# A change to a kernel

A Trainium2 kernel in raw Bass. Each change is traced through the code before it is run; then its result is given, and at the end why.

## The inputs

From the reference program:

~~~python
D_MODEL = 2048
BATCH = 1
SEQ = 256
DEPTH = 1
GMLP_CHUNK = 128
GMLP_GROUPS = 4
GMLP_GROUP_DIM = 128
GMLP_WIDTH = GMLP_GROUPS * GMLP_GROUP_DIM
DN_HEADS = 8
DN_HEAD_DIM = 128
DN_WIDTH = DN_HEADS * DN_HEAD_DIM
DN_CONV = 4
DN_CHUNK = 64
XA_HEADS = 4
XA_HEAD_DIM = 128
XA_WIDTH = XA_HEADS * XA_HEAD_DIM
N_MEM = 256
MIX_WIDTH = GMLP_WIDTH + DN_WIDTH + XA_WIDTH
EPS = 1e-6
SEG_WIDTHS = (GMLP_WIDTH, GMLP_WIDTH, GMLP_WIDTH,
              DN_WIDTH, DN_WIDTH, DN_WIDTH, DN_WIDTH, DN_HEADS, DN_HEADS,
              XA_WIDTH, XA_WIDTH)
IN_WIDTH = sum(SEG_WIDTHS)
SPLIT_POINTS = tuple(sum(SEG_WIDTHS[:i + 1]) for i in range(len(SEG_WIDTHS) - 1))
CHUNK = 64
Q_BLOCK = 2 * CHUNK
HEAD_DIM = 128
SB_HEADS = 8
FOX_HEADS = 8
SB_WIDTH = SB_HEADS * HEAD_DIM
FOX_WIDTH = FOX_HEADS * HEAD_DIM
IN_SPLITS = [SB_WIDTH, SB_WIDTH, SB_WIDTH,
             FOX_WIDTH, FOX_WIDTH, FOX_WIDTH,
             FOX_HEADS,
             D_MODEL, D_MODEL]
PEER_HEADS = 8
def setup_inputs(seed=0):
    out = dict(first_inputs(seed))
    for name, value in second_inputs(seed + 1).items():
        if name != "x":
            out[name + "_2"] = value
    return out
def setup_inputs(seed=0):
    import zlib
    import numpy as np
    out = dict(_drawn_inputs(seed))
    spreads = {}
    factors = {'mem_norm_g': 4.917,
     'norm_mix_gain_2': 2.681,
     'norm_final_gain_2': 7.358,
     'norm_ffn_gain_2': 4.768}
    for name, (base, spread) in spreads.items():
        noise = np.random.default_rng([zlib.crc32(name.encode()), seed]).standard_normal(out[name].shape)
        drawn = base * np.exp(spread * noise) if base else spread * noise
        out[name] = __import__('jax').numpy.asarray(drawn.astype(out[name].dtype))
    for name, factor in factors.items():
        out[name] = (out[name] * factor).astype(out[name].dtype)
    return out
~~~

## The kernel

This version passes the check below. Parts that the changes do not touch are left out, as marked.

~~~python
import concourse.bass as bass
from concourse import mybir
from concourse.alu_op_type import AluOpType as ALU
from contextlib import ExitStack
F32 = mybir.dt.float32
F32R = mybir.dt.float32r
U32 = mybir.dt.uint32
BF16 = mybir.dt.bfloat16
ACT = mybir.ActivationFunctionType
AX = mybir.AxisListType.X
P = 128
D = 2048
KT = D // P
S = 256
TT = S // P
EPS = 1e-6
SCALE = float(P) ** -0.5
# ... lines 18 to 20 left out
XA_HEADS = 4
GROUPS = 4
CHUNK = 64
CHUNKS = S // CHUNK
LEVELS = 6
TAPS = 4
TOPK = 16
RING = 4
HALF = KT // 2
ONEHOTS = 16
# ... lines 31 to 36 left out
U_KV = 0
U_IN = U_KV + KV_UNITS
# ... lines 39 to 46 left out
IDENT, ONES, TRI_LE, TRI_LT, TRI_GT, C64_LE, C64_GT, IOTA, LEVEL0 = range(9)
NCONST = LEVEL0 + LEVELS
# ... lines 49 to 52 left out
def shape_constants():
# ... lines 54 to 56 left out
    rows = [a == b, a >= 0 * b, a <= b, a < b, a > b, same & (a <= b), same & (a > b), 0 * a + b]
    for lev in range(LEVELS):
# ... lines 59 to 84 left out
def program(nc, ap, out, g_dram):
    ctx = ExitStack()
    with ctx:
        base = [16512]
        def at(name, shape, off, dt=F32):
            return nc.alloc_sbuf_tensor_at(name, shape, dt, offset=off)
# ... lines 91 to 95 left out
        def sem(name):
            return ctx.enter_context(nc.semaphore(name))
        K = 1024
        raw = at("raw", [P, RING, KT, P], take(32 * K))
        X = at("X", [P, KT, S], take(16 * K))
        o_T = take(16 * K)
        T16 = at("T16", [P, KT, S], o_T)
        o_hi, o_lo = take(16 * K), take(16 * K)
# ... lines 104 to 109 left out
        cst = at("cst", [P, NCONST, P], take(NCONST * 512))
        gains = at("gains", [P, 6, KT], take(6 * KT * 4))
        cw = at("cw", [P, 24, TAPS], take(24 * TAPS * 4))
        wab_hi = at("wab_hi", [P, KT, 24], take(KT * 24 * 4), F32R)
        wab_lo = at("wab_lo", [P, KT, 24], take(KT * 24 * 4), F32R)
        small = at("small", [P, 48], take(192))
        rstd = at("rstd", [P, S], take(S * 4))
        o_A = base[0]
        assert all((o - o_whi) % 1024 == 1024 - 64 for o in (o_T, o_hi, o_lo, o_A))
        A = lambda k: o_A + int(k * K)
        def c(n):
            return cst[:, n, :]
        ab_bias, a_log, f_bias, eps = small[:, 16:32], small[:, 32:40], small[:, 40:48], small[:, 9:10]
        ident = c(IDENT)
        ones = c(ONES)
        mixed = at("mixed", [P, KT, S], A(0))
        qkv = at("qkv", [P, 24, S], A(16))
        cq = at("cq", [P, XA_HEADS, S], A(40))
        gv = at("gv", [P, GROUPS, S], A(44))
# ... lines 129 to 135 stand in the diff
        mem_lo = at("mem_lo", [P, KT, S], A(48), F32R)
        wab = at("wab", [P, KT, 24], A(64.5))
        rstd_x = at("rstd_x", [P, S], A(66))
# ... lines 139 to 151 left out
        vt = at("vt", [P, GROUPS, TT, P], o_T)
        vsq = at("vsq", [P, GROUPS, S], o_T + 4 * K)
        mean = at("mean", [P, S], o_T + 8 * K)
        wst = at("wst", [P, GROUPS, P], o_T + 10 * K)
# ... lines 156 to 167 stand in the diff
        odn = at("odn", [P, 8, S], o_lo)
# ... lines 169 to 175 stand in the diff
        gbt = at("gbt", [P, TT, 2, 8], sm + 128)
# ... lines 177 to 184 stand in the diff
        decay = at("decay", [P, 8], sm + 832 + 2 * K)
        qk_sq = at("qk_sq", [P, 8, S], o_T)
        qk_rs = at("qk_rs", [P, 8, S], o_T + 8 * K)
        qa = at("qa", [P, 8, S], o_T)
# ... lines 189 to 231 left out
        banks = ctx.enter_context(nc.psum_tensor("banks", [P, 8, 512], F32))
        unit_ps = banks[:, 0:2, :]
        ps = banks[:, 2:8, :]
        psf = ps.rearrange("p b n -> p (b n)")
# ... lines 236 to 240 left out
        ps_a = banks[:, 4:8, :].rearrange("p b n -> p (b n)")
        ps_b = banks[:, 0:4, :].rearrange("p b n -> p (b n)")
        raw_in = [sem(f"raw_in{r}") for r in range(RING)]
        hi_ready, lo_ready, pe_half = sem("hi_ready"), sem("lo_ready"), sem("pe_half")
        evac = [sem("evac0"), sem("evac1")]
# ... lines 246 to 250 left out
        conv_used, beat = sem("conv_used"), sem("beat")
        signals = {}
        def sg(name):
            if name not in signals:
                signals[name] = sem(name)
            return signals[name]
# ... lines 257 to 259 left out
        GH = HEADS // 2
        SCORES = GH * 3 * P
        at_banks = [psf[:, g * SCORES:(g + 1) * SCORES] for g in range(2)]
        FORGET = 5 * 512
# ... lines 264 to 269 stand in the diff
            return two[:, 0, :], two[:, 1, :]
        block = ctx.enter_context(nc.Block())
        @block.sync
        def _(sp):
# ... lines 274 to 276 left out
            def load(src, u0, i, j):
# ... lines 278 to 281 left out
                sp.dma_start(raw[:, j, :, :].rearrange("p k m -> p (k m)"),
                             src[bass.ds(n, 1)].rearrange("a p n -> p (a n)")).then_inc(raw_in[j], 16)
# ... lines 284 to 317 left out
        def _(pool):
            def lower(u0, u1):
                with pool.Fori(u0 // RING, u1 // RING) as i:
                    for j in range(RING):
                        for h in range(2):
                            s = (2 * j + h) % 4
                            pool.wait_ge(hi_ready, i * 8 + (2 * j + h + 1))
                            pool.tensor_tensor(wlo[:, s, :, :], raw[:, j, h * HALF:(h + 1) * HALF, :],
                                               whi[:, s, :, :].bitcast(F32), ALU.subtract).then_inc(lo_ready, 1)
# ... lines 327 to 333 stand in the diff
            step = Chain(act, a_chain)
            def conv_half(i, u0, d, h):
                j = d % RING
                if h == 0:
                    act.wait_ge(raw_in[j], i * 16 + 16 * ((u0 + d) // RING + 1))
                lead = i * 8 + (2 * (u0 + d) + h - 3)
                if not (isinstance(i, int) and lead <= 0):
                    act.wait_ge(pe_half, lead)
                act.activation(whi[:, (2 * j + h) % 4, :, :], raw[:, j, h * HALF:(h + 1) * HALF, :],
                               ACT.Copy).then_inc(hi_ready, 1)
            def conv_unit(i, u0, d):
                for h in range(2):
                    conv_half(i, u0, d, h)
            def segment(u0, n, body=None, first=False, after=None):
                def run(i):
                    for j in range(RING):
                        if u0 + j + 1 < U_END or not isinstance(i, int):
                            conv_unit(i, u0, j + 1)
                        if body:
                            body(i, j, u0)
                        if after and j in after:
                            after[j]()
                if after is not None:
                    assert n == RING
                    return run(0)
                if body and not first:
                    return evicted_segment(u0, n, body)
                if first:
                    run(0)
                with act.Fori(1 if first else 0, n // RING) as i:
                    run(i)
# ... lines 365 to 444 left out
            cz = mixed[:, 12:16, :]
# ... lines 446 to 452 left out
            act.activation(gbt[:, :, 1, :], gbt[:, :, 1, :], ACT.Sigmoid).then_inc(sg("beta"), 1)
# ... lines 454 to 460 left out
            def centred_squares():
                act.wait_ge(sg("ln_centred"), 1)
                act.activation(vsq[:], gv[:], ACT.Square).then_inc(sg("ln_sq"), 1)
            segment(U_IN + 24, 4, into(mixed[:, 8:12, :], ACT.Silu), after={1: centred_squares})
            def exp_sums():
                act.wait_ge(sg("gcol_in"), 1)
                act.activation(ecol[:], gcol[:], ACT.Exp).then_inc(sg("ecol"), 1)
            def layer_std():
                act.wait_ge(sg("ln_sqsum"), 1)
                rsqrt_of(rstd[:], psf[:, 1536:1536 + S], GROUPS * P).then_inc(sg("ln_std"), 1)
# ... lines 471 to 523 stand in the diff
                rsqrt_of(odn_rs[:, :, cols], scan_ss.rearrange("p (h n) -> p h n", h=8), P).then_inc(sg("odn_rs"), 1)
            for cch in range(CHUNKS):
                pr = slice(CHUNK * (cch % 2), CHUNK * (cch % 2) + CHUNK)
# ... lines 527 to 567 left out
            def forget_weights(g, t):
                act.wait_ge(sg("fx_max"), g + 1)
                for n in range(t * GH, (t + 1) * GH):
                    src = za_g[g][:, n * P:(n + 1) * P] if n < GH else za_g[g][:, GH * P + (n - GH) * S:GH * P + (n - GH + 1) * S]
                    col = slice(2 * GH * g + n, 2 * GH * g + n + 1)
# ... lines 573 to 685 left out
        def _(dve):
# ... lines 687 to 714 left out
            def normed_unit(u0, u, dst, by, scale=None):
# ... lines 716 to 719 left out
                else:
                    ins = dve.scalar_tensor_tensor(dst, src, scale, by[:], ALU.mult, ALU.mult)
                ins.then_inc(evac[u % 2], 1)
            def segment(u0, n, body):
                with dve.Fori(0, n // RING) as i:
                    for j in range(RING):
                        dve.wait_ge(pe_half, i * 8 + (2 * (u0 + j) + 2))
                        body(i, j).then_inc(evac[j % 2], 1)
            def blk(t, i, j):
                return t[:, bass.ds(i * RING + j, 1), :]
            def into(dst, scale=None):
                def body(i, j):
                    src = unit_ps[:, j % 2:j % 2 + 1, 0:S]
# ... lines 733 to 736 left out
            def tile_sum(dst, src, done=None):
                ins = dve.tensor_reduce(dst, src.rearrange("p k n -> p n k"), AX, ALU.add)
# ... lines 739 to 776 left out
            f3 = lambda t: t[:].rearrange("p a n -> p (a n)")
# ... lines 778 to 783 left out
            dve.scalar_tensor_tensor(g_, g_, -1.0, decay[:].unsqueeze(1).broadcast_to([P, TT, 8]), ALU.mult, ALU.mult).then_inc(sg("g_col"), 1)
            dve.wait_ge(sg("xa_exp"), 8)
            step(dve.reciprocal(rs[:, 0:8], rs[:, 0:8]))
            dve.tensor_tensor(xa_p[:], xa_p[:], rs[:, 0:8].unsqueeze(2).broadcast_to([P, 8, S]), ALU.mult).then_inc(sg("xa_norm"), 1)
# ... lines 788 to 790 left out
            dve.tensor_tensor(mixed[:, 12:16, :].rearrange("p h n -> p (h n)"), psf[:, 0:1024],
                              mixed[:, 12:16, :].rearrange("p h n -> p (h n)"), ALU.mult).then_inc(sg("xa_done"), 1)
            dve.wait_ge(sg("ln_sum"), 1)
            step(dve.tensor_scalar(mean[:], psf[:, 1024:1024 + S], 1.0 / (GROUPS * P), None, ALU.mult))
            dve.tensor_tensor(gv[:], gv[:], mean[:].unsqueeze(1).broadcast_to([P, GROUPS, S]), ALU.subtract).then_inc(sg("ln_centred"), 1)
            dve.wait_ge(tab_ld, 32)
            dve.tensor_tensor(wst[:], wst[:], c(TRI_LE).unsqueeze(1).broadcast_to([P, GROUPS, P]), ALU.mult).then_inc(sg("ws_masked"), 1)
            dve.wait_ge(sg("gsum_mm"), 1)
# ... lines 799 to 888 stand in the diff
                dve.wait_ge(sg("odn_rs"), cch + 1)
                step(dve.scalar_tensor_tensor(o, o, small[:, 0:1], odn_rs[:, :, cols], ALU.mult, ALU.mult))
                dve.tensor_tensor(gate, gate, o, ALU.mult).then_inc(sg("mixed_done"), 1)
            dve.wait_ge(sg("egl"), 1)
# ... lines 893 to 898 stand in the diff
                dve.tensor_copy(vn[cch % 2][pr, 0:4, :].rearrange("p h n -> p (h n)"), val[cch // 2][pr, 0:512]).then_inc(sg("vnew"), 1)
                for h4 in range(0, 8, 4) if cch < CHUNKS - 1 else ():
                    dve.wait_ge(sg("ds_mm"), 2 * cch + h4 // 4 + 1)
# ... lines 902 to 905 left out
                    for h in range(h4, h4 + 4):
                        ins = dve.scalar_tensor_tensor(st[(cch + 1) % 2][:, h, :], st[cch % 2][:, h, :], egl[:, h, cch:cch + 1],
                                                       scan_ds[:, h * P:(h + 1) * P], ALU.mult, ALU.add)
                    ins.then_inc(sg("state"), 1)
                dve.wait_ge(sg("o_mm"), cch + 1)
                dve.tensor_copy(odn[:, :, cch * CHUNK:(cch + 1) * CHUNK], scan_o.rearrange("p (h n) -> p h n", h=8)).then_inc(sg("o_out"), 1)
# ... lines 912 to 1212 left out
        def _(pe):
            def mm(o, lhsT, rhs, start=True, stop=True, **k):
                return nc.tensor.matmul(o, lhsT, rhs, start=start, stop=stop, **k)
# ... lines 1216 to 1271 left out
            def unit(u, hi=xhi, lo=xlo, fresh=None, between=None):
                unit_body(u - u % 2, u % 2, hi, lo, u // 2, False, fresh, between)
            def segment(u0, n, paired=False, hi=xhi, lo=xlo, fresh=None, between=None):
                for j in range(2):
                    unit_body(u0, j, hi, lo, u0 // 2, paired, fresh if j == 0 or paired else None, between if j == 0 else None, j == 1 and u0 + 1 in PAUSED)
                with pe.Fori(1, n // 2) as i:
                    for j in range(2):
                        unit_body(i * 2 + u0, j, hi, lo, i + u0 // 2, paired)
# ... lines 1280 to 1297 left out
            def tr(o, i, idn=None):
                return nc.tensor.transpose(o, i, ident if idn is None else idn)
# ... lines 1300 to 1353 left out
            pe.wait_ge(evac[0], (U_IN + 20) // 2)
            pe.wait_ge(evac[1], (U_IN + 20) // 2)
# ... lines 1356 to 1365 left out
            for t in range(TT):
                for x, m in enumerate((C64_LE, C64_GT)):
                    z = mm(psf[:, 768 + (2 * t + x) * 8:768 + (2 * t + x + 1) * 8], c(m), gbt[:, t, 0, :])
            z.then_inc(sg("gsum_mm"), 1)
            pe.wait_ge(sg("ln_sq"), 1)
# ... lines 1371 to 1447 stand in the diff
                        pe.wait_ge(sg("inv_upd"), lev * 4 + (g - 1))
                    for n in range(4 * g, 4 * g + 4):
                        mm(pq(g)[0][:, (n % 4) * P:(n % 4 + 1) * P], qt[:, n, :], xt[:, n, :])
# ... lines 1451 to 1457 stand in the diff
            def clear(bank, rows=slice(0, P)):
                zeros = vn[0][CHUNK:CHUNK + 1, 0:2, :].rearrange("p h n -> p (h n)").bitcast(BF16)
                mm(bank[rows], zeros[:, 0:rows.stop - rows.start], zeros, True, False)
# ... lines 1461 to 1466 stand in the diff
                        clear(val[t][:, b * 512:(b + 1) * 512], rows_)
            for t, rows_ in ((1, halves[1]), (1, halves[0]), (0, halves[1]), (0, halves[0])):
                first_chunk = t == 0 and rows_ == halves[0]
# ... lines 1470 to 1476 stand in the diff
                    pe.wait_ge(sg("odn_rs"), cch)
                mm(scan_ss, ones, odn_sq[:, :, cch * CHUNK:(cch + 1) * CHUNK]).then_inc(sg("odn_ss"), 1)
            pe.wait_ge(sg("q_decayed"), 1)
            o = lambda h: scan_o[:, h * CHUNK:(h + 1) * CHUNK]
            for cch in range(CHUNKS):
                t, po = cch // 2, CHUNK * (cch % 2)
                pr = slice(po, po + CHUNK)
                if cch:
                    for h in range(8):
                        if h % 4 == 0:
                            pe.wait_ge(sg("state"), 2 * (cch - 1) + h // 4 + 1)
                        z = mm(val[t][pr, h * P:(h + 1) * P], kcd[:, 2 * h + t, pr], st[cch % 2][:, h, :], False, last(h))
                    z.then_inc(sg("vnew_mm"), 1)
# ... lines 1490 to 1496 stand in the diff
                if cch < CHUNKS - 1:
                    for h in range(8):
                        z = mm(scan_ds[:, h * P:(h + 1) * P], kd[:, 2 * h + t, :], vn[cch % 2][:, h, :])
# ... lines 1500 to 1522 left out
            def values_by_token(v, g):
                for n in range(2 * GH):
                    z = tr(at_banks[g][:, n * P:(n + 1) * P], v[:, GH * g + n // 2, (n % 2) * P:(n % 2 + 1) * P])
                z.then_inc(sg("vt_mm"), 1)
# ... lines 1527 to 1533 left out
            def logits(g):
                b = at_banks[g]
                for h in range(GH):
                    for t, o, n in ((0, b[:, h * P:(h + 1) * P], P), (1, b[:, GH * P + h * S:GH * P + (h + 1) * S], S)):
                        sl = slice(t * P, (t + 1) * P)
# ... lines 1539 to 1550 left out
            def units(u0, u1):
                for u in range(u0, u1):
                    unit(U_IN2 + u)
# ... lines 1554 to 1661 left out
def kernel(**inputs):
# ... lines 1663 to 1665 left out
    def units(w):
        k, n = w.shape
        return w.reshape(k // P, P, n // P, P).transpose(2, 1, 0, 3).reshape(n // P, P, k)
# ... lines 1669 to 1676 left out
    u, v, z, dq, dk, dv, dz, da, db, cq, cz = (seg(i) for i in range(11))
    w2 = x["w_in_2"][0]
    cuts2 = np.cumsum([0] + [1024] * 6 + [8, 2048, 2048])
    qa, ka, va, qb, kb, vb, fl, ga, gb = (w2[:, cuts2[i]:cuts2[i + 1]] for i in range(9))
# ... lines 1681 to 1684 left out
    small = np.stack([x["dn_dt_bias"][0], np.zeros(8, np.float32), x["dn_a_log"][0], x["b_forget_2"][0]])
    arrays = {
        "mem": features(x["mem"][0]),
        "x": features(x["x"][0]),
# ... lines 1689 to 1695 stand in the diff
        "gmlp_ln": np.concatenate([column(x["gmlp_ln_g"][0]), column(x["gmlp_ln_b"][0])], 1),
        "ws": x["gmlp_ws"][0].transpose(2, 0, 1),
# ... lines 1698 to 1704 stand in the diff
        "w_out2": units(x["w_out_2"][0]),
        "w_q": units(x["w_query_2"][0]),
        "w_exp": np.concatenate([(up if kind == "up" else down)[e] for kind, e in ORDER]),
# ... lines 1708 to 1712 left out
    g_dram = nc.dram_tensor("gates", (16, P, P * 16), F32, kind="Internal").ap()
# ... lines 1714 to 1717 left out
~~~

## The check

Each version is built for the chip and then run in the instruction-level simulator with its race detector on. The run must end, and the outputs must be finite and agree with the reference within bounds. A version can fail by a data race, a semaphore race, a deadlock, NaN or inf, wrong values, a read of memory that it has not written, or a refusal by the build. The simulator fills memory that was never written with NaN and refuses most reads of bytes that still belong to an earlier tile.

## Change 1, to the kernel above

~~~diff
--- before.py
+++ after.py
@@ -129,7 +129,6 @@
         gz = at("gz", [P, GROUPS, S], A(48))
         mk = at("mk", [P, XA_HEADS, S], A(20))
         mvt = at("mvt", [P, TT, XA_HEADS, P], A(56))
-        ycv = at("ycv", [P, 2, S], A(62.25))
         mem_in = at("mem_in", [P, KT, S], A(16))
         mem_sq = at("mem_sq", [P, KT, S], A(0))
         mem_hi = at("mem_hi", [P, KT, S], A(32), F32R)
@@ -156,12 +155,13 @@
         bs_rows = at("bs_rows", [P, GROUPS, P], o_T + 12 * K)
         kbg = at("kbg", [P, 16, P], o_hi)
         kd = at("kd", [P, 16, P], o_hi + 8 * K)
-        at_ = at("at_", [P, 16, P], o_lo)
+        at_ = at("at_", [P, 16, P], o_T)
         ait = at("ait", [P, 16, P], o_lo + 8 * K)
-        pt = at("pt", [P, 16, P], o_T)
+        pt = at("pt", [P, 16, P], o_lo)
         qt = at("qt", [P, 16, P], o_T + 8 * K)
         dec = at("dec", [P, 16, P], A(40))
-        xt = at("xt", [P, 16, P], A(56))
+        xt = at("xt", [P, 16, P], A(40))
+        lev_a = at("lev_a", [P, 16, P], A(56))
         expr = at("expr", [P, 8, S], A(48))
         st = [at("st0", [P, 8, P], A(48)), at("st1", [P, 8, P], A(56))]
         vn = [at("vn0", [P, 8, P], A(52)), at("vn1", [P, 8, P], A(60))]
@@ -169,7 +169,7 @@
         odn_sq = at("odn_sq", [P, 8, S], o_T)
         odn_rs = at("odn_rs", [P, 8, S], A(40))
         vb = at("vb", [P, 16, P], A(32))
-        kcd = at("kcd", [P, 16, P], A(24))
+        kcd = at("kcd", [P, 16, P], A(16))
         sm = A(64.5)
         nx = at("nx", [P, 16], sm)
         rs = at("rs", [P, 16], sm + 64)
@@ -177,8 +177,9 @@
         gcol = at("gcol", [P, TT, 2, 8], sm + 256)
         ecol = at("ecol", [P, TT, 2, 8], sm + 384)
         bex = at("bex", [P, TT, 8], sm + 512)
-        gc8 = at("gc8", [8, S], sm + 640)
-        bt8 = at("bt8", [8, S], sm + 640 + K)
+        gc8 = at("gc8", [8, S], A(52))
+        bt8 = at("bt8", [8, S], A(53))
+        ycv = at("ycv", [P, 2, S], sm + 640)
         ab16 = at("ab16", [16, S], sm + 640)
         egl = at("egl", [P, 8, CHUNKS], sm + 640 + 2 * K)
         splus = at("splus", [P, TT, 8], sm + 768 + 2 * K)
@@ -264,6 +265,8 @@
         za_g = [za[:].rearrange("p h n -> p (h n)")[:, g * SCORES:(g + 1) * SCORES] for g in range(2)]
         zb_g = [zb[:].rearrange("p h n -> p (h n)")[:, g * SCORES:(g + 1) * SCORES] for g in range(2)]
         val = (banks[:, 6:8, :].rearrange("p b n -> p (b n)"), banks[:, 0:2, :].rearrange("p b n -> p (b n)"))
+        pair_ps = val
+        row_dram = [g_dram[0, n:n + 1, :] for n in range(2)]
         scan_o, scan_ds, scan_ss = banks[:, 2, :], banks[:, 3:5, :].rearrange("p b n -> p (b n)"), banks[:, 5, :]
         def pq(g):
             two = banks[:, 6:8, :] if g % 2 == 0 else banks[:, 0:2, :]
@@ -327,7 +330,7 @@
             lower(0, U_OUT)
             pool.wait_ge(sg("exp_row"), 1)
             pool.wait_ge(sg("qk"), 1)
-            pool.tensor_tensor(qkv[:, 0:8, :], qkv[:, 0:8, :], expr[:], ALU.mult).then_inc(sg("q_decayed"), 1)
+            pool.tensor_tensor(qkv[:, 8:16, :], qkv[:, 8:16, :], expr[:], ALU.mult).then_inc(sg("q_decayed"), 1)
             lower(U_OUT, U_END)
         @block.scalar
         def _(act):
@@ -471,53 +474,60 @@
             def head_squares(w):
                 if w == 0:
                     act.wait_ge(sg("sgu"), 1)
+                act.wait_ge(conv_used, 8 * w + 8)
                 act.activation(qk_sq[:], qkv[:, 8 * w:8 * w + 8, :], ACT.Square).then_inc(sg("qk_sq"), 1)
             def head_norms(w):
                 act.wait_ge(sg("qk_ss"), w + 1)
                 if w:
                     act.wait_ge(sg("qk_scaled"), w)
                 rsqrt_of(qk_rs[:].rearrange("p h n -> p (h n)"), ps_a, 1).then_inc(sg("qk_rs"), 1)
-            def conv_quad(i, after={}):
-                for j in range(RING):
-                    conv_unit(i, U_IN + 28, j + 1)
-                    if i or j:
-                        n = i * RING + j - 1
-                        act.wait_ge(evac[n % 2], (U_IN + 28 + n) // 2 + 1)
-                        act.activation(qkv[:, bass.ds(i * RING + (j - 1), 1), :], ycv[:, (j + 1) % 2:(j + 1) % 2 + 1, :], ACT.Silu
-                                       ).then_inc(conv_used, 1)
-                    if j in after:
-                        after[j]()
-            conv_quad(0, {1: layer_std, 2: exp_sums})
-            conv_quad(1)
-            conv_quad(2)
-            conv_quad(3, {1: lambda: head_squares(0)})
-            conv_quad(4, {1: lambda: head_norms(0), 2: lambda: head_squares(1)})
-            conv_quad(5, {2: lambda: head_norms(1)})
+            def store_rows():
+                for n, rows in enumerate((gc8, bt8)):
+                    act.dma_start(row_dram[n].rearrange("a (h n) -> (a h) n", h=8), rows[:]).then_inc(sg("rows_out"), 16)
+            def load_rows():
+                act.wait_ge(sg("rows_out"), 2 * 16)
+                act.wait_ge(sg("v_t"), 1)
+                for n, rows in enumerate((dec, lev_a)):
+                    act.dma_start(rows[:].rearrange("p a n -> p (a n)"), row_dram[n].broadcast_to([P, 8 * S])).then_inc(sg("rows_in"), 16)
+            def exp_rows():
+                act.wait_ge(sg("rows_in"), 2 * 16)
+                act.wait_ge(sg("gmlp_gated"), 1)
+                act.activation(expr[:].rearrange("p h n -> p (h n)"), dec[:].rearrange("p a n -> p (a n)"), ACT.Exp).then_inc(sg("exp_row"), 1)
+            def exp_differences():
+                act.wait_ge(sg("dec_arg"), 2)
+                act.activation(dec[:], dec[:], ACT.Exp).then_inc(sg("dec_exp"), 1)
+            beside = {2: (layer_std,), 3: (exp_sums, store_rows), 9: (load_rows,), 11: (lambda: head_squares(0),),
+                      14: (lambda: head_norms(0), exp_rows), 16: (lambda: head_squares(1),),
+                      17: (lambda: head_norms(1), exp_differences)}
+            for n in range(24):
+                conv_unit(0, U_IN + 28, n + 1)
+                if n:
+                    act.wait_ge(evac[(n - 1) % 2], (U_IN + 28 + n - 1) // 2 + 1)
+                    act.activation(qkv[:, n - 1, :], ycv[:, (n - 1) % 2, :], ACT.Silu).then_inc(conv_used, 1)
+                for work in beside.get(n, ()):
+                    work()
             act.wait_ge(evac[1], U_OUT // 2)
             act.activation(qkv[:, 23, :], ycv[:, 1, :], ACT.Silu).then_inc(conv_used, 1)
-            act.wait_ge(sg("dec_arg"), 16)
-            act.activation(expr[:].rearrange("p h n -> p (h n)"), ps_a, ACT.Exp).then_inc(sg("exp_row"), 1)
-            act.activation(dec[:], dec[:], ACT.Exp).then_inc(sg("dec_exp"), 1)
-            act.wait_ge(sg("k_t"), 1)
-            act.wait_ge(sg("kbg"), 2)
-            for n in range(16):
-                h, t = n // 2, n % 2
-                act.activation(kd[:, n, :], ps_b[:, n * P:(n + 1) * P], ACT.Copy, scale=ecol[:, t, 1, h:h + 1]).then_inc(sg("kd"), 1)
-            act.wait_ge(sg("v_dt"), 1)
-            for n in range(16):
-                h, t = n // 2, n % 2
-                act.activation(vb[:, n, :], ps_b[:, n * P:(n + 1) * P], ACT.Copy, scale=gbt[:, t, 1, h:h + 1]).then_inc(sg("vb"), 1)
             for g in range(4):
                 act.wait_ge(sg("inv_p0"), g + 1)
                 act.activation(pt[:, 4 * g:4 * g + 4, :].rearrange("p a n -> p (a n)"), ps[:, g, :], ACT.Copy
                                ).then_inc(sg("inv_upd"), 1)
+            act.wait_ge(sg("qk_out"), 2)
             with act.Fori(1, LEVELS) as lev:
                 for g in range(4):
                     act.wait_ge(sg("inv_x"), lev * 4 + (g - 3))
                     act.activation(xt[:, 4 * g:4 * g + 4, :].rearrange("p a n -> p (a n)"), ps[:, g, :], ACT.Copy
                                    ).then_inc(sg("inv_xc"), 1)
-            act.wait_ge(sg("kcd_mm"), 1)
-            act.activation(kcd[:].rearrange("p a n -> p (a n)"), psf[:, 0:2048], ACT.Copy, scale=-1.0).then_inc(sg("kcd"), 1)
+            act.wait_ge(sg("k_t"), 1)
+            for n in (*range(8, 16), *range(8)):
+                if n == 0:
+                    act.wait_ge(sg("kbg"), 2)
+                h, t = n // 2, n % 2
+                act.activation(kd[:, n, :], psf[:, n * P:(n + 1) * P], ACT.Copy, scale=ecol[:, t, 1, h:h + 1]).then_inc(sg("kd"), 1)
+            act.wait_ge(sg("v_dt"), 1)
+            for n in range(16):
+                h, t = n // 2, n % 2
+                act.activation(vb[:, n, :], pair_ps[n // 8][:, (n % 8) * P:(n % 8 + 1) * P], ACT.Copy, scale=gbt[:, t, 1, h:h + 1]).then_inc(sg("vb"), 1)
             def odn_norm(cch):
                 cols = slice(cch * CHUNK, (cch + 1) * CHUNK)
                 act.wait_ge(sg("odn_ss"), cch + 1)
@@ -799,90 +809,107 @@
             step(dve.tensor_copy(gc8[:], psf[0:8, 512:512 + S]))
             step(dve.tensor_copy(bt8[:], psf[0:8, 256:512]))
             dve.tensor_copy(gcol[:].rearrange("p a b h -> p (a b h)"), psf[:, 768:800]).then_inc(sg("gcol_in"), 1)
-            def conv(i):
-                for j in range(RING):
-                    ps_ = unit_ps[:, j % 2, :]
-                    w = lambda k: cw[:, bass.ds(i * RING + j, 1), k:k + 1].rearrange("p a k -> p (a k)")
-                    y = ycv[:, j % 2, :]
-                    if j >= 2 or i:
-                        dve.wait_ge(conv_used, i * 4 + (j - 1))
-                    dve.wait_ge(pe_half, i * 8 + (2 * (U_IN + 28 + j) + 2))
-                    step(dve.tensor_scalar(y, ps_[:, 0:S], w(TAPS - 1), None, ALU.mult))
-                    for late in range(1, TAPS):
-                        ins = dve.scalar_tensor_tensor(y[:, late:], ps_[:, 0:S - late], w(TAPS - 1 - late), y[:, late:], ALU.mult, ALU.add)
-                        if late < TAPS - 1:
-                            step(ins)
-                        else:
-                            ins.then_inc(evac[j % 2], 1)
+            def conv(n):
+                ps_ = unit_ps[:, n % 2, :]
+                w = lambda k: cw[:, n, k:k + 1]
+                y = ycv[:, n % 2, :]
+                if n >= 2:
+                    dve.wait_ge(conv_used, n - 1)
+                dve.wait_ge(pe_half, 2 * (U_IN + 28 + n) + 2)
+                step(dve.tensor_scalar(y, ps_[:, 0:S], w(TAPS - 1), None, ALU.mult))
+                for late in range(1, TAPS):
+                    ins = dve.scalar_tensor_tensor(y[:, late:], ps_[:, 0:S - late], w(TAPS - 1 - late), y[:, late:], ALU.mult, ALU.add)
+                    if late < TAPS - 1:
+                        step(ins)
+                    else:
+                        ins.then_inc(evac[n % 2], 1)
             def scale_heads(w):
                 t = qkv[:, 8 * w:8 * w + 8, :]
                 dve.wait_ge(sg("qk_rs"), w + 1)
-                dve.scalar_tensor_tensor(t, qk_rs[:], (SCALE, 1.0)[w], t, ALU.mult, ALU.mult).then_inc(sg("qk_scaled"), 1)
-            conv(0)
-            dve.wait_ge(sg("ecol"), 1)
-            step(dve.tensor_tensor(bex[:], gbt[:, :, 1, :], ecol[:, :, 0, :], ALU.mult))
-            dve.wait_ge(sg("ln_std"), 1)
-            step(dve.tensor_tensor(gv[:], gv[:], rstd[:].unsqueeze(1).broadcast_to([P, GROUPS, S]), ALU.mult))
-            for g in range(GROUPS):
-                ins = dve.tensor_scalar(gv[:, g, :], gv[:, g, :], small[:, 1 + g:2 + g], small[:, 5 + g:6 + g], ALU.mult, ALU.add)
-            ins.then_inc(sg("ln_out"), 1)
-            conv(1)
-            dve.wait_ge(sg("v_t"), 1)
-            dve.tensor_copy(vt[:].rearrange("p g a n -> p (g a n)"), psf[:, 2048:3072]).then_inc(sg("v_tc"), 1)
-            conv(2)
-            dve.wait_ge(sg("sgu"), 1)
-            oa = mixed[:, 0:4, :].rearrange("p g n -> p (g n)")
-            spatial = psf[:, 1024:2048].rearrange("p (g a n) -> p g a n", g=GROUPS, a=TT)
-            step(dve.tensor_tensor(spatial, spatial, bs_rows[:].unsqueeze(2).broadcast_to([P, GROUPS, TT, P]), ALU.add))
-            dve.tensor_tensor(oa, psf[:, 1024:2048], oa, ALU.mult).then_inc(sg("gmlp_out"), 1)
-            dve.wait_ge(sg("gmlp_out"), 1)
-            step(dve.tensor_tensor(oa, oa, gz[:].rearrange("p g n -> p (g n)"), ALU.mult))
-            conv(3)
-            conv(4)
-            scale_heads(0)
-            conv(5)
-            scale_heads(1)
+                dve.scalar_tensor_tensor(t, qk_rs[:], (1.0, SCALE)[w], t, ALU.mult, ALU.mult).then_inc(sg("qk_scaled"), 1)
             v4 = lambda t: t[:].rearrange("p (h a) n -> p h a n", a=2)
-            pk = ps_b.rearrange("p (h a n) -> p h a n", h=8, a=2)
-            dve.wait_ge(sg("row_bc"), 1)
-            for h in range(8):
-                for t in range(TT):
-                    dve.tensor_scalar(dec[:, 2 * h + t, :], ps_a[:, h * S + t * P:h * S + (t + 1) * P],
-                                      gcol[:, t, 0, h:h + 1], 0.0, ALU.subtract, ALU.min).then_inc(sg("dec_arg"), 1)
-            dve.wait_ge(sg("k_t"), 1)
-            for t in range(TT):
-                dve.tensor_tensor(v4(kbg)[:, :, t, :], pk[:, :, t, :], bex[:, t, :].unsqueeze(2).broadcast_to([P, 8, P]), ALU.mult).then_inc(sg("kbg"), 1)
-            dve.wait_ge(sg("dec_exp"), 1)
-            step(dve.tensor_tensor(dec[:], dec[:], c(C64_LE).unsqueeze(1).broadcast_to([P, 16, P]), ALU.mult))
-            dve.wait_ge(sg("kk"), 1)
-            dve.tensor_tensor(f3(at_), ps_a, f3(dec), ALU.mult).then_inc(sg("kk_out"), 1)
-            dve.wait_ge(sg("qk"), 1)
-            dve.tensor_tensor(f3(ait), ps_a, f3(dec), ALU.mult).then_inc(sg("qk_out"), 1)
-            dve.wait_ge(sg("exp_row"), 1)
-            dve.tensor_copy(egl[:], expr[:].rearrange("p h (c n) -> p h c n", n=CHUNK)[:, :, :, CHUNK - 1]).then_inc(sg("egl"), 1)
-            dve.wait_ge(sg("beta_bc"), 1)
-            dve.wait_ge(sg("kk_out"), 1)
             four = lambda t, g: t[:, 4 * g:4 * g + 4, :]
             flat4 = lambda t, g: four(t, g).rearrange("p a n -> p (a n)")
-            for g in range(4):
-                step(dve.tensor_tensor(flat4(at_, g), ps_b[:, g * 512:(g + 1) * 512], flat4(at_, g), ALU.mult))
-                step(dve.tensor_tensor(four(dec, g), four(at_, g), c(LEVEL0).unsqueeze(1).broadcast_to([P, 4, P]), ALU.mult))
-                dve.tensor_tensor(four(qt, g), ident.unsqueeze(1).broadcast_to([P, 4, P]), four(dec, g), ALU.subtract).then_inc(sg("inv_q0"), 1)
-            dve.wait_ge(sg("inv_q0"), 4)
-            for g in range(4):
-                dve.tensor_tensor(four(dec, g), four(at_, g), c(LEVEL0 + 1).unsqueeze(1).broadcast_to([P, 4, P]), ALU.mult).then_inc(sg("inv_a"), 1)
-            def level(lev, last=False):
-                if not last:
-                    for g in range(4):
-                        m = cst[:, bass.ds(lev + (LEVEL0 + 1), 1), :].broadcast_to([P, 4, P])
-                        dve.wait_ge(sg("inv_x"), lev * 4 + (g - 3))
-                        dve.tensor_tensor(four(dec, g), four(at_, g), m, ALU.mult).then_inc(sg("inv_a"), 1)
+            def layer_norm_out():
+                dve.wait_ge(sg("ecol"), 1)
+                step(dve.tensor_tensor(bex[:], gbt[:, :, 1, :], ecol[:, :, 0, :], ALU.mult))
+                dve.wait_ge(sg("ln_std"), 1)
+                step(dve.tensor_tensor(gv[:], gv[:], rstd[:].unsqueeze(1).broadcast_to([P, GROUPS, S]), ALU.mult))
+                for g in range(GROUPS):
+                    ins = dve.tensor_scalar(gv[:, g, :], gv[:, g, :], small[:, 1 + g:2 + g], small[:, 5 + g:6 + g], ALU.mult, ALU.add)
+                ins.then_inc(sg("ln_out"), 1)
+            def values_by_token():
+                dve.wait_ge(sg("v_t"), 1)
+                dve.tensor_copy(vt[:].rearrange("p g a n -> p (g a n)"), psf[:, 2048:3072]).then_inc(sg("v_tc"), 1)
+            def spatial_gating():
+                dve.wait_ge(sg("sgu"), 1)
+                oa = mixed[:, 0:4, :].rearrange("p g n -> p (g n)")
+                spatial = psf[:, 0:1024].rearrange("p (g a n) -> p g a n", g=GROUPS, a=TT)
+                step(dve.tensor_tensor(spatial, spatial, bs_rows[:].unsqueeze(2).broadcast_to([P, GROUPS, TT, P]), ALU.add))
+                step(dve.tensor_tensor(oa, psf[:, 0:1024], oa, ALU.mult))
+                dve.tensor_tensor(oa, oa, gz[:].rearrange("p g n -> p (g n)"), ALU.mult).then_inc(sg("gmlp_gated"), 1)
+            def decay_differences():
+                col = lambda t: gcol[:, t, 0, :].unsqueeze(2).broadcast_to([P, 8, P])
+                dve.wait_ge(sg("exp_row"), 1)
+                for t in range(TT):
+                    step(dve.tensor_tensor(v4(dec)[:, :, t, :], v4(dec)[:, :, t, :], col(t), ALU.min))
+                for t in range(TT):
+                    dve.tensor_tensor(v4(dec)[:, :, t, :], v4(dec)[:, :, t, :], col(t), ALU.subtract).then_inc(sg("dec_arg"), 1)
+            def chunk_ends():
+                dve.tensor_copy(egl[:], expr[:].rearrange("p h (c n) -> p h c n", n=CHUNK)[:, :, :, CHUNK - 1]).then_inc(sg("egl"), 1)
+            def decay_mask():
+                dve.wait_ge(sg("dec_exp"), 1)
+                step(dve.tensor_tensor(dec[:], dec[:], c(C64_LE).unsqueeze(1).broadcast_to([P, 16, P]), ALU.mult))
+            def decay_beta():
+                step(dve.tensor_tensor(lev_a[:], lev_a[:], dec[:], ALU.mult))
+            def key_products():
+                dve.wait_ge(sg("kk"), 1)
+                step(dve.tensor_tensor(f3(at_), ps_a, f3(lev_a), ALU.mult))
+                step(dve.tensor_tensor(lev_a[:], at_[:], c(LEVEL0).unsqueeze(1).broadcast_to([P, 16, P]), ALU.mult))
+            def first_inverse():
+                for g in range(4):
+                    dve.tensor_tensor(four(qt, g), ident.unsqueeze(1).broadcast_to([P, 4, P]), four(lev_a, g), ALU.subtract).then_inc(sg("inv_q0"), 1)
+                dve.wait_ge(sg("inv_q0"), 4)
+                for g in range(4):
+                    dve.tensor_tensor(four(lev_a, g), four(at_, g), c(LEVEL0 + 1).unsqueeze(1).broadcast_to([P, 4, P]), ALU.mult).then_inc(sg("inv_a"), 1)
+            beside = {3: (layer_norm_out,), 7: (values_by_token,), 10: (spatial_gating,), 15: (decay_differences,),
+                      16: (lambda: scale_heads(0),), 17: (chunk_ends,), 18: (lambda: scale_heads(1), decay_mask),
+                      19: (decay_beta,), 20: (key_products,), 21: (first_inverse,)}
+            for n in range(24):
+                conv(n)
+                for work in beside.get(n, ()):
+                    work()
+            dve.wait_ge(sg("qk"), 1)
+            for t in range(2):
+                dve.tensor_tensor(f3(ait)[:, t * 1024:(t + 1) * 1024], pair_ps[t], f3(dec)[:, t * 1024:(t + 1) * 1024], ALU.mult
+                                  ).then_inc(sg("qk_out"), 1)
+            def level(lev):
+                for g in range(4):
+                    m = cst[:, bass.ds(lev + (LEVEL0 + 1), 1), :].broadcast_to([P, 4, P])
+                    dve.wait_ge(sg("inv_x"), lev * 4 + (g - 3))
+                    dve.tensor_tensor(four(lev_a, g), four(at_, g), m, ALU.mult).then_inc(sg("inv_a"), 1)
                 for g in range(4):
                     dve.wait_ge(sg("inv_pq"), lev * 4 + (g - 3))
                     step(dve.tensor_tensor(flat4(pt, g), flat4(pt, g), pq(g)[0], ALU.subtract))
                     dve.tensor_tensor(flat4(qt, g), flat4(qt, g), pq(g)[1], ALU.subtract).then_inc(sg("inv_upd"), 1)
+            def last_update(g):
+                dve.wait_ge(sg("inv_pq"), 4 * (LEVELS - 2) + g + 1)
+                dve.tensor_tensor(flat4(qt, g), flat4(qt, g), pq(g)[1], ALU.subtract).then_inc(sg("inv_upd"), 1)
             step.loop(1, LEVELS - 1, 4, level)
-            level(LEVELS - 1, last=True)
+            def decayed_keys(half):
+                pk = psf[:, 0:2048].rearrange("p (h a n) -> p h a n", h=8, a=2)
+                hs = slice(4 * half, 4 * half + 4)
+                for t in range(TT):
+                    dve.tensor_tensor(v4(kbg)[:, hs, t, :], pk[:, hs, t, :], bex[:, t, hs].unsqueeze(2).broadcast_to([P, 4, P]), ALU.mult
+                                      ).then_inc(sg("kbg"), 1)
+            last_update(0)
+            dve.wait_ge(sg("k_t"), 1)
+            decayed_keys(0)
+            last_update(1)
+            dve.wait_ge(sg("kd"), 8)
+            decayed_keys(1)
+            last_update(2)
+            last_update(3)
             def finish(cch):
                 cols = slice(cch * CHUNK, (cch + 1) * CHUNK)
                 o, gate = odn[:, :, cols], mixed[:, 4:12, cols]
@@ -893,6 +920,9 @@
             dve.wait_ge(sg("q_decayed"), 1)
             dve.memset(vn[0][CHUNK:P], 0.0).then_inc(sg("vn_zero"), 1)
             dve.memset(vn[1][0:CHUNK], 0.0).then_inc(sg("vn_zero"), 1)
+            dve.wait_ge(sg("kcd_mm"), 1)
+            for t in range(2):
+                dve.tensor_scalar(f3(kcd)[:, t * 1024:(t + 1) * 1024], psf[:, t * 1024:(t + 1) * 1024], -1.0, None, ALU.mult).then_inc(sg("kcd"), 1)
             for cch in range(CHUNKS):
                 pr = slice(CHUNK * (cch % 2), CHUNK * (cch % 2) + CHUNK)
                 dve.wait_ge(sg("vnew_mm"), cch + 1)
@@ -1371,77 +1401,61 @@
             for g in range(GROUPS):
                 z = mm(psf[:, 1536:1536 + S], ones, vsq[:, g, :], g == 0, g == GROUPS - 1)
             z.then_inc(sg("ln_sqsum"), 1)
-            segment(U_IN + 28, 8)
-            pe.wait_ge(sg("ln_out"), 1)
-            for g in range(GROUPS):
-                for t in range(TT):
-                    z = tr(psf[:, 2048 + (2 * g + t) * P:2048 + (2 * g + t + 1) * P], gv[:, g, t * P:(t + 1) * P])
-            z.then_inc(sg("v_t"), 1)
-            segment(U_IN + 36, 4)
-            pe.wait_ge(sg("v_tc"), 1)
-            pe.wait_ge(sg("ws_masked"), 1)
-            for g in range(GROUPS):
-                for t in range(TT):
-                    o = psf[:, 1024 + (2 * g + t) * P:1024 + (2 * g + t + 1) * P]
-                    z = mm(o, vt[:, g, t, :], wst[:, g, :])
-            z.then_inc(sg("sgu"), 1)
+            def values_by_token_first():
+                pe.wait_ge(sg("ln_out"), 1)
+                for g in range(GROUPS):
+                    for t in range(TT):
+                        z = tr(psf[:, 2048 + (2 * g + t) * P:2048 + (2 * g + t + 1) * P], gv[:, g, t * P:(t + 1) * P])
+                z.then_inc(sg("v_t"), 1)
+            def spatial_products():
+                pe.wait_ge(sg("v_tc"), 1)
+                pe.wait_ge(sg("ws_masked"), 1)
+                for g in range(GROUPS):
+                    for t in range(TT):
+                        z = mm(psf[:, (2 * g + t) * P:(2 * g + t + 1) * P], vt[:, g, t, :], wst[:, g, :])
+                z.then_inc(sg("sgu"), 1)
             def head_sums(w):
+                if w:
+                    pe.wait_ge(sg("qk_rs"), w)
                 pe.wait_ge(sg("qk_sq"), w + 1)
                 for h in range(8):
                     z = mm(ps_a[:, h * S:(h + 1) * S], ones, qk_sq[:, h, :])
                 z.then_inc(sg("qk_ss"), 1)
-            segment(U_IN + 40, 4)
-            pe.wait_ge(sg("gmlp_out"), 1)
-            head_sums(0)
-            segment(U_IN + 44, 4)
-            pe.wait_ge(sg("qk_rs"), 1)
-            head_sums(1)
-            segment(U_IN + 48, 4)
-            def rows(dst, src, done):
-                for h in range(8):
-                    z = mm(dst[:, h * S:(h + 1) * S], ident[0:8, h:h + 1].to_broadcast([8, P]), src[:, :])
-                z.then_inc(done, 1)
-            pe.wait_ge(sg("gcol_in"), 1)
-            pe.wait_ge(sg("qk_rs"), 2)
-            rows(ps_a, gc8, sg("row_bc"))
+            def key_products():
+                pe.wait_ge(sg("qk_rs"), 2)
+                pe.wait_ge(sg("qk_scaled"), 1)
+                for n in range(16):
+                    kk = qkv[:, n // 2, (n % 2) * P:(n % 2 + 1) * P]
+                    z = mm(ps_a[:, n * P:(n + 1) * P], kk, kk)
+                z.then_inc(sg("kk"), 1)
+            between = {7: values_by_token_first, 9: spatial_products, 12: lambda: head_sums(0), 16: lambda: head_sums(1), 19: key_products}
+            for n in range(24):
+                unit(U_IN + 28 + n)
+                if n in between:
+                    between[n]()
+            for g in range(4):
+                pe.wait_ge(sg("inv_q0"), g + 1)
+                for n in range(4 * g, 4 * g + 4):
+                    z = tr(ps[:, g, (n % 4) * P:(n % 4 + 1) * P], qt[:, n, :])
+                z.then_inc(sg("inv_p0"), 1)
             pe.wait_ge(evac[0], U_OUT // 2)
             pe.wait_ge(evac[1], U_OUT // 2)
             pe.wait_ge(sg("qk_scaled"), 2)
             for n in range(16):
-                z = tr(ps_b[:, n * P:(n + 1) * P], qkv[:, 8 + n // 2, (n % 2) * P:(n % 2 + 1) * P])
-            z.then_inc(sg("k_t"), 1)
-            pe.wait_ge(sg("exp_row"), 1)
-            for n in range(16):
-                kk = qkv[:, 8 + n // 2, (n % 2) * P:(n % 2 + 1) * P]
-                z = mm(ps_a[:, n * P:(n + 1) * P], kk, kk)
-            z.then_inc(sg("kk"), 1)
-            pe.wait_ge(sg("kd"), 16)
-            pe.wait_ge(sg("kbg"), 2)
-            pe.wait_ge(conv_used, 24)
-            for n in range(16):
-                z = tr(ps_b[:, n * P:(n + 1) * P], qkv[:, 16 + n // 2, (n % 2) * P:(n % 2 + 1) * P])
-            z.then_inc(sg("v_dt"), 1)
-            pe.wait_ge(sg("kk_out"), 1)
-            for n in range(16):
                 sl = slice((n % 2) * P, (n % 2 + 1) * P)
-                z = mm(ps_a[:, n * P:(n + 1) * P], qkv[:, 8 + n // 2, sl], qkv[:, n // 2, sl])
+                z = mm(pair_ps[n // 8][:, (n % 8) * P:(n % 8 + 1) * P], qkv[:, n // 2, sl], qkv[:, 8 + n // 2, sl])
             z.then_inc(sg("qk"), 1)
-            pe.wait_ge(sg("vb"), 16)
-            rows(ps_b, bt8, sg("beta_bc"))
-            for g in range(4):
-                if g == 0:
-                    pe.wait_ge(sg("inv_q0"), 4)
-                for n in range(4 * g, 4 * g + 4):
-                    z = tr(ps[:, g, (n % 4) * P:(n % 4 + 1) * P], qt[:, n, :])
-                z.then_inc(sg("inv_p0"), 1)
             pe.wait_ge(sg("inv_upd"), 4)
-            with pe.Fori(1, LEVELS) as lev:
+            pe.wait_ge(sg("qk_out"), 2)
+            def level_products(lev):
                 for g in range(4):
                     pe.wait_ge(sg("inv_a"), lev * 4 + (g - 3))
                     pe.wait_ge(sg("inv_upd"), lev * 4 + (g - 3))
                     for n in range(4 * g, 4 * g + 4):
-                        z = mm(ps[:, g, (n % 4) * P:(n % 4 + 1) * P], dec[:, n, :], pt[:, n, :])
+                        z = mm(ps[:, g, (n % 4) * P:(n % 4 + 1) * P], lev_a[:, n, :], pt[:, n, :])
                     z.then_inc(sg("inv_x"), 1)
+            with pe.Fori(1, LEVELS - 1) as lev:
+                level_products(lev)
                 for g in range(4):
                     pe.wait_ge(sg("inv_xc"), lev * 4 + (g - 3))
                     if g >= 2:
@@ -1451,7 +1465,27 @@
                     for n in range(4 * g, 4 * g + 4):
                         z = mm(pq(g)[1][:, (n % 4) * P:(n % 4 + 1) * P], xt[:, n, :], qt[:, n, :])
                     z.then_inc(sg("inv_pq"), 1)
+            def by_token_heads(h0, places, done):
+                for n in range(16):
+                    z = tr(places[n // 8][:, (n % 8) * P:(n % 8 + 1) * P], qkv[:, h0 + n // 2, (n % 2) * P:(n % 2 + 1) * P])
+                z.then_inc(done, 1)
+            last_level = LEVELS - 1
+            level_products(last_level)
+            for g in range(4):
+                pe.wait_ge(sg("inv_xc"), last_level * 4 + (g - 3))
+                if g >= 2:
+                    pe.wait_ge(sg("inv_upd"), last_level * 4 + (g - 1))
+                for n in range(4 * g, 4 * g + 4):
+                    z = mm(pq(g)[1][:, (n % 4) * P:(n % 4 + 1) * P], xt[:, n, :], qt[:, n, :])
+                z.then_inc(sg("inv_pq"), 1)
+                if g == 0:
+                    pe.wait_ge(sg("inv_xc"), last_level * 4)
+                    by_token_heads(0, (psf[:, 0:1024], psf[:, 1024:2048]), sg("k_t"))
             pe.wait_ge(sg("inv_upd"), LEVELS * 4)
+            pe.wait_ge(conv_used, 24)
+            by_token_heads(16, pair_ps, sg("v_dt"))
+            pe.wait_ge(sg("kd"), 16)
+            pe.wait_ge(sg("kbg"), 4)
             for n in range(16):
                 z = mm(psf[:, n * P:(n + 1) * P], kbg[:, n, :], qt[:, n, :])
             z.then_inc(sg("kcd_mm"), 1)
@@ -1461,6 +1495,7 @@
             halves = (slice(0, CHUNK), slice(CHUNK, P))
             last = lambda h: h % 4 == 3
             pe.wait_ge(sg("vn_zero"), 2)
+            pe.wait_ge(sg("vb"), 16)
             for t in range(TT):
                 for b in range(2):
                     for rows_ in halves:
@@ -1470,7 +1505,7 @@
                 for h in range(8):
                     z = mm(val[t][rows_, h * P:(h + 1) * P], qt[:, 2 * h + t, rows_], vb[:, 2 * h + t, :], False, first_chunk and last(h))
             z.then_inc(sg("vnew_mm"), 1)
-            pe.wait_ge(sg("kcd"), 1)
+            pe.wait_ge(sg("kcd"), 2)
             def out_sums(cch):
                 pe.wait_ge(sg("odn_sq"), cch + 1)
                 if cch:
@@ -1490,7 +1525,7 @@
                     pe.wait_ge(sg("o_out"), cch)
                     clear(scan_o)
                     for h in range(8):
-                        mm(o(h), st[cch % 2][:, h, :], qkv[:, h, cch * CHUNK:(cch + 1) * CHUNK], False, False)
+                        mm(o(h), st[cch % 2][:, h, :], qkv[:, 8 + h, cch * CHUNK:(cch + 1) * CHUNK], False, False)
                     out_sums(cch - 1)
                 pe.wait_ge(sg("vnew"), cch + 1)
                 pe.wait_ge(sg("vnew_late"), cch + 1)
@@ -1689,7 +1724,7 @@
         "consts": shape_constants(),
         "gains": np.stack([column(x[n].reshape(-1)) for n in
                            ("mem_norm_g", "ln_g", "final_g", "norm_mix_gain_2", "norm_ffn_gain_2", "norm_final_gain_2")], 1),
-        "conv": x["conv_w"][0].reshape(TAPS, 24, P).transpose(2, 1, 0),
+        "conv": x["conv_w"][0].reshape(TAPS, 3, 8, P)[:, [1, 0, 2]].reshape(TAPS, 24, P).transpose(2, 1, 0),
         "w_abf": np.concatenate([da, db, fl], 1).reshape(KT, P, 24).transpose(1, 0, 2),
         "head_rows": np.broadcast_to(small.reshape(1, 32), (P, 32)),
         "dn_g": x["dn_norm_g"][0].reshape(P, 1),
@@ -1698,7 +1733,7 @@
         "bs": np.broadcast_to(x["gmlp_bs"][0].reshape(1, GROUPS, P), (P, GROUPS, P)),
         "sub_keys": x["sub_keys_2"][0].reshape(16, P, P).transpose(2, 0, 1),
         "w_kv": units(x["w_mem_kv"][0]),
-        "w_in": units(np.concatenate([cq, cz, z, u, v, dz, dq, dk, dv], 1)),
+        "w_in": units(np.concatenate([cq, cz, z, u, v, dz, dk, dq, dv], 1)),
         "w_out": units(x["w_out"][0]),
         "w_in2": units(np.concatenate([qa, ka, va, qb, kb, vb, ga, gb], 1)),
         "w_br": br,
~~~

### Trace

1. Hunks in order.
 - Buffers: `ycv` to sm+640; `at_`/`pt` swap o_T and o_lo; `xt` to A(40), over `dec`; new `lev_a` at A(56); `kcd` to A(16); `gc8`/`bt8` to A(52)/A(53).
 - New `pair_ps` (banks 6,7 and 0,1) and `row_dram`.
 - Pool decays `qkv[:, 8:16]`.
 - ACT: conv loop unrolled to 24; row broadcasts go by DMA through `g_dram`; `kd`/`vb` copies move after the inverse.
 - DVE: conv unrolled with a `beside` table; decay, inverse and `kbg` rearranged; `kcd` moves to DVE.
 - PE: units with `between`, last level peeled, waits renumbered.
 - Host: keys before queries in `conv` and `w_in`.

2. Host order. `w_in` is dk, dq, dv and conv groups are `[1, 0, 2]`. Keys are `qkv` 0:8, queries 8:16. The scales are `(1.0, SCALE)[w]`, `kk` uses n//2, `qk` has lhsT keys and rhs queries as before, and Pool and the state product use 8+h. All readers shown agree.

3. `ycv` spans A(65.125) to A(67.125). It covers `ab16` and part of `rstd_x`. The old `gc8`/`bt8` covered the same columns on eight partitions and were written earlier than conv(0), so those lifetimes had ended. `egl` starts at exactly sm+640+2K. `gc8`/`bt8` lie between `gz` (ends A(52)) and `mvt` (starts A(56)); hidden declarations in that gap are not printed.

4. DMA rows. Is `gc8` complete before `store_rows`? At n=3 `exp_sums` waits `gcol_in`, behind both stepped copies. [8,256] matches a 2048-element row of `g_dram` (P*16 = 2048). `load_rows` waits `rows_out` 32, the sum of both full increments, before reading DRAM; the Trainium skill's DMA page says only the full count means landed, and that total needs both. It also waits `v_t`, so PE has finished `gv` (A(44)), and `cq` and `mvt` reads lie earlier on PE. `exp_rows` waits `rows_in` 32 and `gmlp_gated`, so `expr` at A(48) overwrites neither live `gz` nor rows in transfer.

5. Conv counts. n=0,1: no `conv_used` wait. n=2 waits 1, n=12 waits 11, n=23 waits 22; ACT increments silu n-2 in its trip n-1. ACT trip n waits the evac of n-1 on parity (n-1)%2, which DVE increments. `head_squares(1)` needs `conv_used` 16, and trip 16 has just issued silu 15. The conversion of unit n+1 needs PE only through unit n-1.

6. Can the side work deadlock? `ln_std`/`ecol` come from ACT 2/3, used by DVE 3; `v_t` by PE 7, then `v_tc` by DVE 7; `sgu` by PE 9; ACT 11 squares; PE 12 sums; ACT 14 norms, and `exp_row`; DVE 15 arguments, DVE 16 scaling. PE 16 needs ACT 16's squares and ACT 14's norms. ACT 17 needs `qk_ss` 2 and `qk_scaled` 1, both available, then `dec_arg` 2. DVE 18 takes `qk_rs` 2 and `dec_exp`. PE 19 gives `kk` for DVE 20. No wait points forward.

7. The removed `gmlp_out` wait on PE protected `bs_rows` (o_T+12K) from `qk_rs`. Is that open? ACT 14 first waits evac of conv(13); DVE reads `bs_rows` after conv(10), earlier on the strict FIFO. Closed. PSUM: spatial products are now banks 2,3, whose `gcol_in` reads precede `v_tc`. Head sums use 4–7: bank 5's variance read precedes `ln_out`, and banks 6,7 are released by `v_tc`.

8. Decay values: min(row, col) - col equals min(row - col, 0), then exp and mask. `lev_a` holds beta rows times `dec`, and `at_` is `kk` times that, the old product. Steps separate dependent DVE writes. `at_` replaces `qk_sq` after `kk`, behind `head_sums(1)` on PE; `qt` replaces `qk_rs` after DVE itself has read it for `scale_heads(1)`.

9. First inverse. Transposes go to banks 2–5 after `inv_q0`, behind DVE's reads of `kk`. `pt` and `ait` replace `xlo` only after `inv_p0`/`qk`, behind all 24 units; MATMULs complete in order. `qk` goes to 6,7,0,1: evac totals release 0,1, and `inv_q0` releases 6,7. ACT writes `xt` over `dec` only after `qk_out` 2, the last reads of `dec`.

10. Level counts. `inv_upd`: ACT 4, then DVE 4 per level for levels 1..4 gives 20; the last updates give 24. `inv_a`: 4+16 = 20, wanted 20 at level 5, g=3. `inv_x` and `inv_xc` reach 20. Level 4 forms mask LEVEL0+5, the last one. Level bodies have four steps, matching the loop argument. DVE overwrites a `lev_a` group only after that group's `inv_x`. ACT's next `xt` follows the next `inv_x`, behind PE's pq reads.

11. Last level. After g=0 gives `inv_pq` 17, PE waits `inv_xc` 20, releasing banks 2–5, and transposes the keys there. DVE reads heads 0–3 (banks 2,3) while ACT copies n=8..15 (banks 4,5). ACT n=0 waits `kbg` 2; DVE half 1 waits `kd` 8. Is there a bank collision? Each side waits before swapping banks, so none. PE g=2 needs 21 (update 0), g=3 needs 22 (update 1); DVE reaches both without needing g=2. No cycle.

12. Then `inv_upd` 24 and `conv_used` 24 release the value transposes into `pair_ps`. `kd` 16 and `kbg` 4 release banks 2–5 for `kcd`. `vb` 16 precedes clearing val. `kcd` overwrites keys at A(16) after `kcd_mm`, behind `k_t` and `qk` on PE; queries at A(24) stay live. PE waits `kcd` 2, matching two DVE increments.

13. Later aliases. `vn0`/`st0` cover `expr`: DVE waits `egl` and `q_decayed`. `vn1`/`st1` cover `lev_a`: `inv_pq` 20 lies behind its last PE read. `odn` covers dead `pt`; `odn_sq` covers dead `at_`, last read by DVE at level 4, before `o_out`. `odn_rs` covers `xt`, whose PE reads have ended.

14. Operands: PSUM is read by ACT and DVE only, DVE takes one PSUM input each time, and Pool reads SBUF. `unit` does not pass the `PAUSED` flag, and its meaning is left out; the same `unit` serves `U_IN2`.

15. The riskiest new access is `xt` over `dec`, closed by `act.wait_ge(sg("qk_out"), 2)`; next is `qk_rs` over `bs_rows`, closed by the evac of conv(13). No fault remains in the printed lines. The residual risk is in hidden aliases near A(52) and hidden waits on removed names. The forecast is a pass.

Verdict before the run: it passes the check (chance of passing: 82 in 100).

### Result

The version passed the check. It also gave the right result on a Trainium2 chip.

## Why change 1 passed

A near version failed with a data race:

~~~text
PsumBankConflict: PSUM bank conflict (core 0): Activation READ(banks) and the earlier DVE READ(banks) both use PSUM bank 2, partitions 0-31, and nothing orders them: the earlier instruction is DVE instruction #242 and engine Activation is only synchronized with DVE instructions through #238.
Prior Instruction I-4565 : DVE TensorTensor out=[dt.float32@kbg_93_set+128:[[2048, 128], [256, 8], [1, 128]]] in=[dt.float32@banks_set+1152:[[4096, 128], [256, 8], [1, 128]], dt.float32@bex_117_set+8:[[16, 128], [1, 8], [0, 128]]] op=AluOpType.mult  update:S[kbg]++1
[cut]
~~~

From that version to this one (the hunks that bear on the fault; 4 others are left out):

~~~diff
--- before.py
+++ after.py
@@ -520,5 +520,7 @@
                                    ).then_inc(sg("inv_xc"), 1)
             act.wait_ge(sg("k_t"), 1)
-            for n in range(16):
+            for n in (*range(8, 16), *range(8)):
+                if n == 0:
+                    act.wait_ge(sg("kbg"), 2)
                 h, t = n // 2, n % 2
                 act.activation(kd[:, n, :], psf[:, n * P:(n + 1) * P], ACT.Copy, scale=ecol[:, t, 1, h:h + 1]).then_inc(sg("kd"), 1)
@@ -895,10 +897,16 @@
                 dve.tensor_tensor(flat4(qt, g), flat4(qt, g), pq(g)[1], ALU.subtract).then_inc(sg("inv_upd"), 1)
             step.loop(1, LEVELS - 1, 4, level)
+            def decayed_keys(half):
+                pk = psf[:, 0:2048].rearrange("p (h a n) -> p h a n", h=8, a=2)
+                hs = slice(4 * half, 4 * half + 4)
+                for t in range(TT):
+                    dve.tensor_tensor(v4(kbg)[:, hs, t, :], pk[:, hs, t, :], bex[:, t, hs].unsqueeze(2).broadcast_to([P, 4, P]), ALU.mult
+                                      ).then_inc(sg("kbg"), 1)
             last_update(0)
+            dve.wait_ge(sg("k_t"), 1)
+            decayed_keys(0)
             last_update(1)
-            dve.wait_ge(sg("k_t"), 1)
-            pk = psf[:, 0:2048].rearrange("p (h a n) -> p h a n", h=8, a=2)
-            for t in range(TT):
-                dve.tensor_tensor(v4(kbg)[:, :, t, :], pk[:, :, t, :], bex[:, t, :].unsqueeze(2).broadcast_to([P, 8, P]), ALU.mult).then_inc(sg("kbg"), 1)
+            dve.wait_ge(sg("kd"), 8)
+            decayed_keys(1)
             last_update(2)
             last_update(3)
@@ -1471,14 +1479,14 @@
                     z = mm(pq(g)[1][:, (n % 4) * P:(n % 4 + 1) * P], xt[:, n, :], qt[:, n, :])
                 z.then_inc(sg("inv_pq"), 1)
-                if g == 1:
+                if g == 0:
                     pe.wait_ge(sg("inv_xc"), last_level * 4)
-                    by_token_heads(0, sg("k_t"))
+                    by_token_heads(0, (psf[:, 0:1024], psf[:, 1024:2048]), sg("k_t"))
+            pe.wait_ge(sg("inv_upd"), LEVELS * 4)
+            pe.wait_ge(conv_used, 24)
+            by_token_heads(16, pair_ps, sg("v_dt"))
             pe.wait_ge(sg("kd"), 16)
-            pe.wait_ge(sg("kbg"), 2)
-            pe.wait_ge(conv_used, 24)
-            by_token_heads(16, sg("v_dt"))
-            pe.wait_ge(sg("inv_upd"), LEVELS * 4)
+            pe.wait_ge(sg("kbg"), 4)
             for n in range(16):
-                z = mm(pair_ps[n // 8][:, (n % 8) * P:(n % 8 + 1) * P], kbg[:, n, :], qt[:, n, :])
+                z = mm(psf[:, n * P:(n + 1) * P], kbg[:, n, :], qt[:, n, :])
             z.then_inc(sg("kcd_mm"), 1)
             def clear(bank, rows=slice(0, P)):
~~~

Each re-used bank or buffer that the trace follows is released by a counted wait. The easiest place to break is the key readout, where ACT builds `kd` and DVE builds `kbg` from the same transposes in banks 2 to 5. The deciding rule, from the message and the Trainium skill's PSUM page, is that two engines may not access one bank and quadrant unordered, two reads included.

In the near version both engines started after `k_t`: ACT ran `for n in range(16)` from bank 2 upward, and each DVE instruction spanned all eight heads. The message names the DVE `kbg` read at `banks_set+1152` (its t=1 instruction) against an ACT read of bank 2. The ACT instruction is likely a `kd` copy, since the message does not print it.

Here ACT takes `(*range(8, 16), *range(8))`, so it starts in banks 4 and 5 while `decayed_keys(0)` reads banks 2 and 3. ACT enters banks 2 and 3 only after `act.wait_ge(sg("kbg"), 2)`, and DVE enters banks 4 and 5 only after `dve.wait_ge(sg("kd"), 8)`. PE then waits `kd` 16 and `kbg` 4 before it writes banks 2 to 5.

The trace in hindsight. The forecast was right. Step 11 decided it: it assigned the banks on each side and found the two waits that swap them. Step 3 is false in one place: `ycv` covers "part of `rstd_x`". That buffer is 1 KiB from A(66) to A(67), and `ycv` runs from A(65.125) to A(67.125), so all of it is covered. Step 9's claim about `xlo` rests on a left-out declaration, as does step 3's doubt about the gap at A(52) to A(56). The pass settles in the checker the doubts on hidden aliases and on waits for removed names, and the chip run gave the right result.

To carry over. When a change lets ACT and DVE both read one set of PSUM transposes, list the banks each instruction touches in issue order and check that a wait separates the engines on every shared bank, read against read included.
